# A change to a kernel

A Trainium2 kernel in raw Bass. Each change is traced through the code before it is run; then its result is given, and at the end why.

## The inputs

From the reference program:

~~~python
D_MODEL = 1024
BATCH = 1
SEQ = 256
DEPTH = 1
N_META = 16
CONV_W = D_MODEL // 2
CONV_GROUPS = 8
LRU_W = D_MODEL // 2
LRU_HEADS = 8
D_MIX = CONV_W + LRU_W
D_IN = 2 * CONV_W + 2 * LRU_W
CONV_K = 31
LRU_CONV_K = 4
RG_C = 8.0
N_EXPERTS = 32
TOP_K = 4
D_EXPERT = D_MODEL
SWIGLU_ALPHA = 1.702
SWIGLU_LIMIT = 7.0
NORM_EPS = 1e-6
LN_EPS = 1e-5
kernel_name = "hymba_conformer_rglru_moe_block"
_drawn_inputs = setup_inputs
def setup_inputs(seed: int = 0) -> dict:
    key = jax.random.key(seed)
    ks = jax.random.split(key, 24)
    f32 = jnp.float32
    L = DEPTH
    nrm = lambda k, shape, fan_in: jax.random.normal(k, shape, f32) * (fan_in ** -0.5)
    small = lambda k, shape, s=0.02: jax.random.normal(k, shape, f32) * s
    blk = LRU_W // LRU_HEADS
    u = jax.random.uniform(ks[14], (L, LRU_W), f32, 0.9, 0.999)
    a0 = u ** (1.0 / RG_C)
    lam = jnp.log(a0) - jnp.log1p(-a0)
    return {
        "x": jax.random.normal(ks[0], (BATCH, SEQ, D_MODEL), f32),
        "meta_tokens": jax.random.normal(ks[1], (N_META, D_MODEL), f32),
        "g_mix": 1.0 + small(ks[2], (L, D_MODEL)),
        "w_in": nrm(ks[3], (L, D_MODEL, D_IN), D_MODEL),
        "conv_dw_w": nrm(ks[4], (L, CONV_K, CONV_W), CONV_K),
        "conv_dw_b": small(ks[5], (L, CONV_W)),
        "conv_ln_g": 1.0 + small(ks[6], (L, CONV_W)),
        "conv_ln_b": small(ks[7], (L, CONV_W)),
        "lru_conv_w": nrm(ks[8], (L, LRU_CONV_K, LRU_W), LRU_CONV_K),
        "lru_conv_b": small(ks[9], (L, LRU_W)),
        "lru_wa": nrm(ks[10], (L, LRU_HEADS, blk, blk), blk),
        "lru_ba": small(ks[11], (L, LRU_W)),
        "lru_wx": nrm(ks[12], (L, LRU_HEADS, blk, blk), blk),
        "lru_bx": small(ks[13], (L, LRU_W)),
        "lru_lambda": lam,
        "w_out": nrm(ks[15], (L, D_MIX, D_MODEL), D_MIX),
        "g_ffn": 1.0 + small(ks[16], (L, D_MODEL)),
        "w_router": nrm(ks[17], (L, D_MODEL, N_EXPERTS), D_MODEL),
        "b_router": small(ks[18], (L, N_EXPERTS), 0.01),
        "w_gate_up": nrm(ks[19], (L, N_EXPERTS, D_MODEL, 2 * D_EXPERT), D_MODEL),
        "b_gate_up": small(ks[20], (L, N_EXPERTS, 2 * D_EXPERT)),
        "w_down": nrm(ks[21], (L, N_EXPERTS, D_EXPERT, D_MODEL), D_EXPERT),
        "b_down": small(ks[22], (L, N_EXPERTS, D_MODEL)),
        "g_final": 1.0 + small(ks[23], (D_MODEL,)),
    }
def setup_inputs(seed=0):
    import zlib
    import numpy as np
    out = dict(_drawn_inputs(seed))
    spreads = {}
    factors = {'lru_ba': 14.985, 'lru_bx': 10.75, 'b_gate_up': 5.563, 'b_down': 6.398, 'g_final': 8.45}
    for name, (base, spread) in spreads.items():
        noise = np.random.default_rng([zlib.crc32(name.encode()), seed]).standard_normal(out[name].shape)
        drawn = base * np.exp(spread * noise) if base else spread * noise
        out[name] = __import__('jax').numpy.asarray(drawn.astype(out[name].dtype))
    for name, factor in factors.items():
        out[name] = (out[name] * factor).astype(out[name].dtype)
    return out
~~~

## The kernel

This version passes the check below. Parts that the changes do not touch are left out, as marked.

~~~python
import concourse.bass as bass
from concourse import mybir
from concourse.alu_op_type import AluOpType as ALU
from contextlib import ExitStack
import numpy as np
f32 = mybir.dt.float32
bf16 = mybir.dt.bfloat16
i32 = mybir.dt.int32
ACT = mybir.ActivationFunctionType
AX = mybir.AxisListType
P = 128
D = 1024
KD = D // P
META = 16
SEQ = 256
T = META + SEQ
TT = SEQ // P
# ... lines 18 to 23 left out
NE = 32
TOPK = 4
F2 = 2 * D
# ... lines 27 to 37 left out
GP = 4
PK = KD // GP
C_ID, C_SLOT = 0, P
# ... lines 41 to 44 left out
C_COLS = C_THRC + 1
# ... lines 46 to 59 left out
def build(nc, x, meta, g_mix, w_in, cdw, cdb, clg, clb, lcw, lcb, lwa, lba, lwx, lbx, lam,
          w_out, g_ffn, w_router, b_router, w_gu, b_gu, w_dn, b_dn, g_final, const, out):
    ctx = ExitStack()
    with ctx:
        def sb(name, cols, dt=f32):
            return ctx.enter_context(nc.sbuf_tensor(name, [P, cols], dt))
        def sem(name):
            return ctx.enter_context(nc.semaphore(name))
        gu_ring = ctx.enter_context(nc.sbuf_tensor("gu_ring", [P, 2, KD, F2], f32))
        dn_ring = ctx.enter_context(nc.sbuf_tensor("dn_ring", [P, 2, KD, D], f32))
        xh = ctx.enter_context(nc.sbuf_tensor("xh", [P, TT, D], f32))
# ... lines 71 to 74 left out
        cst = sb("cst", C_COLS)
# ... lines 76 to 82 left out
        ident = cst[:, C_ID:C_ID + P]
# ... lines 84 to 116 left out
        xn = xh
        hT = xT[:, :, META:]
        xglu = reg3[:, 0:512]
        xgT = xglu.rearrange("p (k s) -> p k s", k=KD)
        xgn = reg3[:, 512:1024]
        actT = reg3[:, 1024:1536]
        sigm = actT
        gT = reg3[:, 1536:1792]
        wonehot = reg3[:, 1792:2048].rearrange("p (t s) -> p t s", t=TT)
        onehot = reg3[:, 2048:2176].rearrange("p (t s) -> p t s", t=TT)
        lin = reg4[:, 0:512]
        actv = lin
        yv = reg4[:, 512:1024]
# ... lines 130 to 180 left out
        std2, rstd2 = tiny[:, 28:30], tiny[:, 30:32]
# ... lines 182 to 188 left out
        bank += [ctx.enter_context(nc.psum_tensor(f"bank{i}", [P, 512], f32)) for i in range(4, 8)]
        accb = [[bank[0], bank[1]], [bank[2], bank[3]]]
        gub = [bank[4], bank[5]]
        tb, db = bank[6], bank[7]
        lgn = bank[5][:, 0:2 * (NE + 1)].rearrange("p (t e) -> p t e", t=TT)
        def tap_sum(c, i):
            return bank[4 + c][:, SEQ * i:SEQ * (i + 1)]
        def first_part(i):
            return (db if i % 2 else tb)[:, P * (i // 2):P * (i // 2 + 1)]
        def hacc(d):
            return bank[d % 4][:, SEQ * (d // 4):SEQ * (d // 4 + 1)]
        def col(v, c):
# ... lines 201 to 211 stand in the diff
        guh_in = [[sem(f"guh_in{s}_{j}") for j in range(2)] for s in range(2)]
        dq_in = [[sem(f"dq_in{s}_{j}") for j in range(4)] for s in range(2)]
        dh_in = [[sem(f"dh_in{s}_{j}") for j in range(2)] for s in range(2)]
        dw_in = [sem("dw_in0"), sem("dw_in1")]
        gu_used = [sem("gu_used0"), sem("gu_used1")]
        row_in, row_used = [sem(f"row_in{j}") for j in range(GP)], sem("row_used")
        dn_used = sem("dn_used")
        wout_used = sem("wout_used")
        dv = sem("dve_step")
# ... lines 221 to 234 left out
        rt2_ok, rinv2_ok, back_ps, xn_ok = sem("rt2_ok"), sem("rinv2_ok"), sem("back_ps"), sem("xn_ok")
        ex_in, ex_ok, mask_ok, pos_ps = sem("ex_in"), sem("ex_ok"), sem("mask_ok"), sem("pos_ps")
        x_dve, x_pe, fx_ok, q_ok = sem("x_dve"), sem("x_pe"), sem("fx_ok"), sem("q_ok")
        oh_ok, gath_ps, xg_ok = sem("oh_ok"), sem("gath_ps"), sem("xg_ok")
        xgc_ok, xgT_ps = sem("xgc_ok"), sem("xgT_ps")
        first_ps, first_ok, sqs_ok = sem("first_ps"), sem("first_ok"), sem("sqs_ok")
# ... lines 241 to 248 stand in the diff
        gu_v = w_gu[0].rearrange("e (p k) n -> e p (k n)", p=P)
        dn_v = w_dn[0].rearrange("e (p k) n -> e p (k n)", p=P)
        def gu_slot(s, j):
            return gu_ring[:, s, PK * j:PK * (j + 1), :].rearrange("p k n -> p (k n)")
        def gu_rows(e, j):
            return gu_v[e, :, PK * F2 * j:PK * F2 * (j + 1)]
# ... lines 255 to 266 left out
        def win_at(p):
            if p < 2:
                return gu_ring[:, 0, p, :].rearrange("p (k b n) -> p k b n", k=KD, b=2)
            first = p - p % 2
            both = gu_ring[:, 0, first:first + 2, :].rearrange("p a f -> p (a f)").rearrange("p (k b n) -> p k b n", k=KD, b=2)
            return both[:, :, :, P * (p % 2):P * (p % 2 + 1)]
        def win_sem(p, b):
            return win_in[p if p < 2 else 1 + p // 2][b]
        vec_rows = [(V_CW, 16, cdw[0, 0:16, :]), (V_CW + 16, TAPS - 16, cdw[0, 16:TAPS, :]), (V_CB, 1, cdb), (V_LG, 1, clg), (V_LB, 1, clb), (V_LW, LTAPS, lcw[0]),
                    (V_LCB, 1, lcb), (V_BA, 1, lba), (V_BX, 1, lbx)]
# ... lines 277 to 283 stand in the diff
                piece = win_at(p)
                for b in (1, 0):
                    k = 4 if b and not p else 0
                    if k:
                        sp.dma_start(piece[:, 0:k, b, :], w_in_v[:, 0:k, 2 * (p // CC) + b, p % CC, :]).then_inc(win0_in, 16)
# ... lines 289 to 302 left out
            def first_load(j):
                sp.dma_start(gu_slot(1, j), gu_rows(0, j)).then_inc(gu_in[1][j], 16)
# ... lines 305 to 316 left out
            sp.dma_start(cst[:, P:], const[:, P:C_COLS]).then_inc(cst_in, 16)
            sp.dma_start(tri, const[:, C_TRI:]).then_inc(cst_in, 16)
# ... lines 319 to 326 left out
            for b in range(2):
                sp.dma_start(tails[64 + 32 * b:96 + 32 * b, :], b_dn[0, :, 512 * b:512 * b + 512]).then_inc(tail_in, 16)
            sp.dma_start(gfin_rows, g_final.rearrange("(b n) -> b n", b=2)).then_inc(gfin_in, 16)
            def gu_quarters(s, e, free):
                for j in range(GP):
                    sp.wait_ge(gu_used[s], free[j])
                    sp.dma_start(gu_slot(s, j), gu_rows(e, j)).then_inc(gu_in[s][j], 16)
            def gu_single_rows(e):
                for j in range(GP):
                    k = PK * j
                    if j == 0:
                        for b in range(2):
                            sp.wait_ge(row_used, b + 1)
                            sp.dma_start(half_row(gu_ring[:, 1, 0, :], b), half_row(gu_v[e, :, 0:F2], b)).then_inc(row_in[0], 16)
                    else:
                        sp.wait_ge(row_used, j + 2)
                        sp.dma_start(gu_ring[:, 1, k, :], gu_v[e, :, F2 * k:F2 * (k + 1)]).then_inc(row_in[j], 16)
                    sp.wait_ge(gu_used[1], j + 1)
                    sp.dma_start(gu_ring[:, 1, k + 1, :], gu_v[e, :, F2 * (k + 1):F2 * (k + 2)]).then_inc(gu_in[1][j], 16)
            def gu_part(s, e, free, j):
                sp.wait_ge(gu_used[s], free + j)
# ... lines 348 to 351 left out
            def dn_load(s, e, done):
                sp.wait_ge(dn_used, done + 1)
                sp.dma_start(dn_slot(s, 0, 4), dn_rows(e, 0, 4)).then_inc(dh_in[s][0], 16)
                sp.wait_ge(y_ps, done + 1)
                sp.dma_start(dn_slot(s, 4, 8), dn_rows(e, 4, 8)).then_inc(dh_in[s][1], 16)
            def dn_whole(s, e, done):
                sp.wait_ge(y_ps, done + 1)
                sp.dma_start(dn_slot(s, 0, KD), dn_rows(e, 0, KD)).then_inc(dw_in[s], 16)
            def dn_piece(s, e, a, b, done):
                sp.dma_start(dn_slot(s, a, b), dn_rows(e, a, b)).then_inc(done, 16)
# ... lines 362 to 364 left out
            def second_load(j):
                sp.dma_start(gu_slot(0, j), gu_rows(1, j)).then_inc(gu_in[0][j], 16)
# ... lines 367 to 375 left out
            sp.wait_ge(tri_ok, 2)
# ... lines 377 to 380 left out
            dn_piece(1, 0, 4, 6, dq_in[1][2])
            sp.wait_ge(h_ps, KD)
            dn_piece(1, 0, 6, 8, dq_in[1][3])
            gu_single_rows(2)
# ... lines 385 to 398 stand in the diff
            dn_load(0, 5, 3)
            with sp.Fori(3, NE // 2 - 2) as g:
# ... lines 401 to 410 left out
            sp.wait_ge(dn_used, NE - 3)
            dn_piece(1, NE - 2, 0, 2, dq_in[1][0])
            dn_piece(1, NE - 2, 2, 4, dq_in[1][1])
            sp.wait_ge(y_ps, NE - 3)
            dn_piece(1, NE - 2, 4, 6, dq_in[1][2])
            dn_piece(1, NE - 2, 6, 8, dq_in[1][3])
            sp.wait_ge(dn_used, NE - 2)
# ... lines 418 to 420 left out
            sp.wait_ge(y_ps, NE - 2)
# ... lines 422 to 431 left out
            for i, (t, b) in enumerate(((0, 0), (0, 1), (1, 1))):
                h = slice(512 * b, 512 * b + 512)
                sp.wait_ge(out_ok, i + 1)
                sp.dma_start(out[0, t * P:(t + 1) * P, h], outb[:, t, h]).then_inc(out_done, 16)
            sp.wait_ge(out_done, 32 * TT)
# ... lines 437 to 493 left out
        def _(act):
# ... lines 495 to 555 left out
            def lru_rx(c):
# ... lines 557 to 560 left out
                nc.scalar.activation(rx[:, c, 3:3 + T], bank[b][:, 0:T], ACT.Copy).then_inc(zx_act, 1)
                act.wait_ge(zx_act, c + 1)
                nc.scalar.activation(lu[:, c, :], rx[:, c, 0:T], ACT.Identity, scale=col(V_LW, c), bias=col(V_LCB, c)).then_inc(tap_act, 1)
# ... lines 564 to 575 left out
            nc.scalar.activation(lnr, bank[5][:, 0:SEQ], ACT.Sqrt, scale=1.0 / CW, bias=ln_eps).then_inc(lns_ok, 1)
            def lru_gate(c):
                act.wait_ge(lg_ps, c + 1)
                nc.scalar.activation(ltau[:, c, :], bank[6 - 2 * (c % 2)][:, 0:T], ACT.Tanh, scale=0.5, bias=hba[:, c:c + 1]).then_inc(lg_act, 1)
                nc.scalar.activation(li[:, c, :], bank[7 - 2 * (c % 2)][:, 0:T], ACT.Tanh, scale=0.5, bias=hbx[:, c:c + 1]).then_inc(lg_act, 1)
                act.wait_ge(lg_act, 3 * c + 1)
                nc.scalar.activation(ltau[:, c, :], ltau[:, c, :], ACT.Tanh, scale=sp2[:, c:c + 1], bias=sp2[:, c:c + 1]).then_inc(lg_act, 1)
                act.wait_ge(lg_act, 3 * c + 3)
                nc.scalar.activation(lr[:, c, :], ltau[:, c, :], ACT.Identity, bias=one_col).then_inc(lr_act, 1)
# ... lines 585 to 588 left out
            for c in range(CC):
                act.wait_ge(yn_ok, c + 1)
                nc.scalar.activation(yc[:, c, :], yc[:, c, :], ACT.Silu, bias=col(V_LB, c), scale=col(V_LG, c)).then_inc(mixc_ok, 1)
# ... lines 592 to 598 left out
            for c in range(CC):
                act.wait_ge(rinv_ok, c + 1)
                nc.scalar.activation(rx[:, c, 0:T], lr[:, c, :], ACT.Identity, scale=2.0, bias=minus_one).then_inc(la_act, 1)
# ... lines 602 to 605 left out
            nc.scalar.activation(std2, lgn[:, :, NE], ACT.Sqrt, scale=1.0 / D, bias=eps_col).then_inc(rt2_ok, 1)
            act.wait_ge(rinv2_ok, 1)
            for c in (slice(0, 2), slice(2, 4)):
                for i, (b, t) in enumerate(((0, 0), (0, 1), (1, 0), (1, 1))):
                    act.wait_ge(back_ps, i + 1)
                    nc.scalar.activation(xn[:, t, :].rearrange("q (h c p) -> q h c p", h=2, c=4)[:, :, c, 64 * b:64 * b + 64],
                                         accb[t][b][:, :].rearrange("q (p c h) -> q h c p", c=4, h=2)[:, :, c, :], ACT.Copy,
                                         scale=rstd2[:, t:t + 1]).then_inc(xn_ok, 1)
# ... lines 614 to 619 stand in the diff
            def expert(n):
                act.wait_ge(glu_ok, n + 1)
                nc.scalar.activation(sigm, xglu, ACT.Sigmoid, scale=1.702).then_inc(sg_ok, 1)
# ... lines 623 to 633 stand in the diff
                act.wait_ge(glu_ok, n + 1)
                nc.scalar.activation(out, xglu, ACT.Sigmoid, scale=1.702).then_inc(sg_ok, 1)
            def gates_copy(n):
# ... lines 637 to 650 stand in the diff
            gates_copy(NE - 1)
            act.wait_ge(q_ok, 1)
            n_x = act.value_load(qi[0:1, XCOLS:XCOLS + 1], min_val=0, max_val=XCOLS - 1)
            with act.If(n_x > 0):
                gather_copy(NE)
# ... lines 656 to 658 left out
            def square(t):
                nc.scalar.activation(sqb[:, t, :], pair[t][:, :], ACT.Square, accum_out=ssq3[:, t:t + 1]).then_inc(fin_sq, 1)
            def root(t):
                act.wait_ge(fin_sq, t + 1)
                nc.scalar.activation(rstd3[:, t:t + 1], ssq3[:, t:t + 1], ACT.Sqrt, scale=1.0 / D, bias=eps_col).then_inc(rt3_ok, 1)
            act.wait_ge(bd_ps, 2)
            square(0)
            root(0)
            act.wait_ge(bd_ps, 4)
            act.wait_ge(fin_ev, 1)
            square(1)
            root(1)
            act.wait_ge(inv3_ok, 2)
            nc.scalar.activation(outb[:, 1, 0:512], outb[:, 1, 0:512], ACT.Copy, scale=rstd3[:, 1:2]).then_inc(out_act, 1)
            act.wait_ge(out_act, 1)
            act.dma_start(out[0, P:2 * P, 0:512], outb[:, 1, 0:512]).then_inc(out_done, 16)
        @block.vector
        def _(v):
            step = [0]
            def link(ins):
                step[0] += 1
                ins.then_inc(dv, 1)
                v.wait_ge(dv, step[0])
            def mark(ins):
                step[0] += 1
                ins.then_inc(dv, 1)
# ... lines 685 to 696 left out
            v.wait_ge(x_in[0], 16)
            V.tensor_tensor_reduce(out=sq_scr[:, 0:D], in0=xh[:, 0, :], in1=xh[:, 0, :], scale=1.0, scalar=0.0,
                                   op0=ALU.mult, op1=ALU.add, accum_out=ssq[:, 0:1]).then_inc(sq0_ok, 1)
# ... lines 700 to 805 left out
            for c in range(CC):
                V.scalar_tensor_tensor(yc[:, c, :], bank[4][:, 0:SEQ], -1.0 / CW, yc[:, c, :], ALU.mult, ALU.add).then_inc(xc_ok, 1)
            for c in range(1, CC):
                v.wait_ge(sq2_ok, c + 1)
                V.tensor_tensor(lnr, lnsq[:, 0, :] if c == 1 else lnr, lnsq[:, c, :], ALU.add).then_inc(sqs_ok, 1)
# ... lines 811 to 832 left out
            for d in range(KD):
                v.wait_ge(h_ps, d + 1)
                V.tensor_tensor(hT[:, d, :], hacc(d), hT[:, d, :], ALU.add).then_inc(h_ok, 1)
            for b in range(4):
                ins = V.tensor_copy(selt[b * NE:(b + 1) * NE, 0:NE], ident[b * NE:(b + 1) * NE, b * NE:(b + 1) * NE])
# ... lines 838 to 840 left out
            select(0)
            v.wait_ge(lgp_ps, 4)
# ... lines 843 to 851 stand in the diff
            V.tensor_tensor(mask0, lg[:, :, 0:1], v4, ALU.is_ge).then_inc(mask_ok, 1)
            v.wait_ge(mask_ok, 1)
# ... lines 854 to 864 left out
            def chosen():
                link(V.scalar_tensor_tensor(eq, ceq, float(TOPK), eq, ALU.is_le, ALU.mult))
                V.tensor_tensor(mask[:, :, :], gt[:, :, :], eq, ALU.add).then_inc(mask_ok, 1)
                V.tensor_tensor(ex[:, :, :], lg[:, :, :], mx[:, :, 0:1].to_broadcast([P, TT, NE]), ALU.subtract).then_inc(ex_in, 1)
            c9 = slice(0, CAND)
            def gathered(n):
                v.wait_ge(xgT_ps, n + 1)
                V.tensor_tensor(xgT[:, :, :], tb[:, :].rearrange("p (k s) -> p k s", k=KD),
                                gffn[:, :].unsqueeze(2).to_broadcast([P, KD, SLOTS]), ALU.mult).then_inc(xg_ok, 1)
            def first_gathered(i):
                k = 2 * i
# ... lines 876 to 890 stand in the diff
            link(V.reciprocal(den[:, :, :], den[:, :, :]))
            link(V.tensor_tensor(gatet[:, :, 0:NE], ex[:, :, :], den[:, :, 0:1].to_broadcast([P, TT, NE]), ALU.mult))
            def over_64():
                v.wait_ge(x_pe, 1)
                V.tensor_scalar(fx[c9, 0:1], db[c9, 0:1], cst[c9, C_THRC:C_THRC + 1], None, ALU.is_gt)
                V.tensor_scalar(fxb, db[c9, 0:1], cst[c9, C_THRC:C_THRC + 1], None, ALU.is_gt).then_inc(x_dve, 1)
            def list_places():
                v.wait_ge(x_pe, 2)
                V.tensor_copy(fx[c9, 1:2], db[c9, 1:2]).then_inc(fx_ok, 1)
                for i in range(3):
                    r = slice(NE * i, NE * i + NE)
                    V.tensor_copy(rr[r, :].rearrange("p (j e) -> p j e", j=4), ident[r, r].unsqueeze(1).to_broadcast([NE, 4, NE]))
                v.wait_ge(fx_ok, 1)
                V.tensor_scalar(sel96, cst[c9, C_IOTA:C_IOTA + XCOLS], fx[c9, 1:2], fx[c9, 0:1], ALU.is_equal, ALU.mult).then_inc(x_dve, 1)
# ... lines 905 to 911 stand in the diff
                    ins = V.tensor_scalar(wonehot[:, t, :].rearrange("p (h s) -> p h s", h=2), slot_no.unsqueeze(1).to_broadcast([P, 2, SLOTS]), post[:, t, bass.ds(n, 1)], gatet[:, t, bass.ds(n, 1)], ALU.is_equal, ALU.mult)
                ins.then_inc(oh_ok, 1)
                if between:
                    between()
                v.wait_ge(gu_used[s], freed)
                def half(a, b):
                    return a.rearrange("p (k q) -> p k q", k=4)[:, :, 64 * b:64 * b + 64]
                for b in range(2):
                    glu_v = gub[b][:, :].rearrange("p (q k two) -> p two k q", k=4, two=2)
                    ins = V.tensor_scalar(half(xglu, b), glu_v[:, 0], 7.0, None, ALU.min)
                ins.then_inc(glu_ok, 1)
                for b in range(2):
                    glu_v = gub[b][:, :].rearrange("p (q k two) -> p two k q", k=4, two=2)
                    ins = V.tensor_scalar(half(lin, b), glu_v[:, 1], 7.0, -7.0, ALU.min, ALU.max)
# ... lines 926 to 935 stand in the diff
            def freed_even(g):
                return g * 2 + 6
            def freed_odd(g):
                return g * 2 + 4
# ... lines 940 to 946 stand in the diff
            def list_copies():
                v.wait_ge(x_pe, 3)
                V.tensor_copy(postT, tb[0:NE, 0:SEQ])
                V.tensor_copy(gateT[64:128, :], tb[64:128, SEQ:2 * SEQ])
                V.tensor_copy(sel32, db[0:NE, 0:XCOLS])
                V.tensor_copy(sel32b, db[top32, 0:XCOLS])
                V.tensor_copy(selt[:, NE:], db[:, XCOLS:2 * XCOLS])
                V.tensor_copy(qi[0:1, :], db[0:1, 2 * XCOLS:3 * XCOLS + 1]).then_inc(x_dve, 1)
# ... lines 955 to 972 left out
            v.wait_ge(y_ps, NE)
            V.tensor_copy(yv, tb[:, :]).then_inc(y_ok, 1)
# ... lines 975 to 983 left out
            def gained(t, b):
                h = slice(512 * b, 512 * b + 512)
                V.tensor_tensor(outb[:, t, h], accb[t][b][:, :], gfin[b], ALU.mult).then_inc(fin_ev, 1)
            def inverse(t):
                v.wait_ge(rt3_ok, t + 1)
                V.reciprocal(rstd3[:, t:t + 1], rstd3[:, t:t + 1]).then_inc(inv3_ok, 1)
            def finished(t, b):
                h = slice(512 * b, 512 * b + 512)
                v.wait_ge(inv3_ok, t + 1)
                V.scalar_tensor_tensor(outb[:, t, h], accb[t][b][:, :], rstd3[:, t:t + 1], gfin[b], ALU.mult, ALU.mult).then_inc(out_ok, 1)
            v.wait_ge(bd_ps, 4)
# ... lines 995 to 1001 left out
        def _(pe):
            mm = nc.tensor.matmul
            def keep_busy(b, n):
                for _ in range(n):
# ... lines 1006 to 1013 stand in the diff
                if t == TT - 1:
                    pe.wait_ge(meta_in, 16)
                    for k in range(KD):
                        nc.tensor.transpose(bank[k][:, 0:META], metah[:, k * P:(k + 1) * P], ident[0:META, 0:META])
                    pe.wait_ge(x_in[t], 16)
# ... lines 1019 to 1033 left out
            def z_half(p, b):
                first = b
                if p == 0 and first:
                    pe.wait_ge(win0_in, 16)
# ... lines 1038 to 1147 left out
            turned_back(0, 1)
            turned_back(1, 1)
            def places(n, m):
# ... lines 1151 to 1159 stand in the diff
            def gather(n, after):
                pe.wait_ge(oh_ok, after)
                for t in range(TT):
                    for h in range(2):
                        ins = mm(tb[64 * h:64 * h + 64, :], onehot[:, t, :], xn[:, t, 512 * h:512 * h + 512],
# ... lines 1165 to 1171 stand in the diff
            def first_gather(i, halves=range(2)):
                for h in halves:
                    for t in range(TT):
                        ins = mm(first_part(i)[:, SLOTS * h:SLOTS * (h + 1)], xn[:, t, 512 * h + P * i:512 * h + P * (i + 1)],
                                 onehot[:, t, :], start=(h == 0 and t == 0), stop=True, skip_group_check=True)
# ... lines 1177 to 1198 stand in the diff
            first_gather(1, (0,))
            c9 = slice(0, CAND)
            def combine(n, last=False, tiles=range(TT)):
                pe.wait_ge(y_ok, n + 1)
                for t in tiles:
                    for h in range(2):
                        ins = mm(accb[t][h][:, :], gT[64 * h:64 * h + 64, t * P:(t + 1) * P], yv[64 * h:64 * h + 64, :],
# ... lines 1206 to 1215 stand in the diff
                for j in range(KD):
                    if before is None and j in (0, 2, 4):
                        pe.wait_ge(first_ok, j // 2 + 1)
                    if before is None and j == 6:
                        pe.wait_ge(xg_ok, 1)
                    if halves and j % 4 == 0:
# ... lines 1222 to 1228 stand in the diff
                            ins = mm(gub[b][64 * h:64 * h + 64, :], xgT[:, j, :],
                                     of_half(gu_ring[:, s, j, 1024 * b:1024 * b + 1024], h),
                                     start=False, stop=(j == KD - 1))
                        if rows_out and j == 0 and b == 0:
# ... lines 1233 to 1239 stand in the diff
            def gates_turned(n):
                pe.wait_ge(gu_read, n + 1)
                for t in range(TT):
# ... lines 1243 to 1264 stand in the diff
                ins.then_inc(y_ps, 1)
            def dn_halves(s, loads):
                return {0: (dh_in[s][0], loads * 16), 4: (dh_in[s][1], loads * 16)}
            def expert_up(n, s, loads, before, hooks=(), before_turn=None, before_down=None, tiles=range(TT), **pieces):
                gate_up(n, s, loads, before, hooks, **pieces)
                if before_turn:
                    before_turn()
                gather(n + 1, n * 2 + 3)
# ... lines 1273 to 1279 stand in the diff
            def expert(n, s, loads, before, loaded, down_with=None, **extra):
                expert_up(n, s, loads, before, **extra)
                down(n, s, loaded, **(down_with or {}))
            def list_places():
                pe.wait_ge(x_dve, 1)
                pe.wait_ge(y_ok, LIST * 2)
                mm(db[c9, 1:2], tri_b[c9, 0:CAND], fxb, start=True, stop=True).then_inc(x_pe, 1)
            def wait_list():
                pe.wait_ge(x_dve, 3)
            def add_b_down():
                pe.wait_ge(tail_in, 32)
# ... lines 1291 to 1295 left out
            def list_counts():
                pe.wait_ge(x_dve, 2)
                pe.wait_ge(y_ok, LIST * 2 + 1)
# ... lines 1299 to 1306 left out
                mm(db[0:1, 3 * XCOLS:3 * XCOLS + 1], fx[c9, 0:1], ones[c9, 0:1], start=True, stop=True).then_inc(x_pe, 1)
            def list_tables():
                pe.wait_ge(y_ok, LIST * 2 + 2)
# ... lines 1310 to 1318 left out
            def gain_rows():
                pe.wait_ge(gfin_in, 16)
                pe.wait_ge(y_ok, LIST * 2 + 3)
# ... lines 1322 to 1326 left out
            def two_experts(g, first=None, then=None):
                expert(g * 2, 1, g - 2, g * 2 - 1, {0: (dw_in[1], (g - 2) * 16)}, halves=True, **(first or {}))
# ... lines 1329 to 1347 stand in the diff
                act_turned(NE - 1)
            def combine_30():
                combine(NE - 2)
                pe.wait_ge(oh_ok, 2 * NE)
                gates_turned(NE - 1)
# ... lines 1353 to 1359 stand in the diff
                gather(NE, 2 * NE + 1)
# ... lines 1361 to 1367 stand in the diff
def kernel(**inputs):
    import numpy as _np
# ... lines 1370 to 1385 left out
~~~

## The check

Each version is built for the chip and then run in the instruction-level simulator with its race detector on. The run must end, and the outputs must be finite and agree with the reference within bounds. A version can fail by a data race, a semaphore race, a deadlock, NaN or inf, wrong values, a read of memory that it has not written, or a refusal by the build. The simulator fills memory that was never written with NaN and refuses most reads of bytes that still belong to an earlier tile. The race detector takes semaphore waits and drains, with what follows from them, as order. Queue order serves between TensorE's matmuls and transposes, except in the row-tile case below; on another engine it does not order a compute instruction's write after an earlier compute instruction's read, whatever the distance. It also counts as data races, when nothing orders them, two engines on one PSUM bank and 32-partition quadrant, reads included; two matmuls from different row tiles of one tiling mode into one bank and quadrant; and two Pool instructions in which different Q7 cores both read or both write the same 16 partitions, the cores being counted from each operand's start partition. A wait on an engine's compute instruction covers its earlier compute instructions. Most reads of SBUF or PSUM bytes last written under another tensor's name are refused, padding included.

## Change 1, to the kernel above

~~~diff
--- before.py
+++ after.py
@@ -201,11 +201,11 @@
             return colv[:, c * NV + v:c * NV + v + 1]
         def gcol(k):
             return colv[:, CC * NV + k:CC * NV + k + 1]
-        id_in, x_in, meta_in = sem("id_in"), [sem("x_in0"), sem("x_in1")], sem("meta_in")
+        x_in, meta_in = [sem("x_in0"), sem("x_in1")], sem("meta_in")
         g_in, lam_in, vec_in, cst_in = sem("g_in"), sem("lam_in"), sem("vec_in"), sem("cst_in")
         tri_ok, selb_ok = sem("tri_ok"), sem("selb_ok")
         lruw_in, route_in, bgu_in = sem("lruw_in"), sem("route_in"), sem("bgu_in")
-        win0_in = sem("win0_in")
+        win0_in, row3_in = sem("win0_in"), sem("row3_in")
         win_in = [[sem(f"win_in{p}_{b}") for b in range(2)] for p in range(2 + (KD - 2) // 2)]
         wout_in = [sem(f"wout_in{j}") for j in range(4)]
         gu_in = [[sem(f"gu_in{s}_{j}") for j in range(GP)] for s in range(2)]
@@ -241,8 +241,8 @@
         glu_ok, gu_read, sg_ok, act_ok = sem("glu_ok"), sem("gu_read"), sem("sg_ok"), sem("act_ok")
         gT_ps, gT_ok, aT_ps, aT_ok = sem("gT_ps"), sem("gT_ok"), sem("aT_ps"), sem("aT_ok")
         y_ps, y_ok = sem("y_ps"), sem("y_ok")
-        tail_in, gfin_in, fin_dve, fin_sq, fin_ev, bd_ps, ms3_ok, rt3_ok, inv3_ok, out_ok, out_act, out_done = (
-            sem(n) for n in ("tail_in", "gfin_in", "fin_dve", "fin_sq", "fin_ev", "bd_ps", "ms3_ok", "rt3_ok", "inv3_ok",
+        tail_in, gfin_in, fin_sq, fin_ev, bd_ps, rt3_ok, inv3_ok, out_ok, out_act, out_done = (
+            sem(n) for n in ("tail_in", "gfin_in", "fin_sq", "fin_ev", "bd_ps", "rt3_ok", "inv3_ok",
                              "out_ok", "out_act", "out_done"))
         w_in_v = w_in[0].rearrange("(k p) (b c n) -> p k b c n", p=P, b=4, c=CC)
         w_out_v = w_out[0].rearrange("(k p) n -> p k n", p=P)
@@ -277,7 +277,7 @@
         block = ctx.enter_context(nc.Block())
         @block.sync
         def _(sp):
-            sp.dma_start(cst[:, C_ID:C_ID + P], const[:, C_ID:C_ID + P]).then_inc(id_in, 16)
+            sp.dma_start(cst[:, C_ID:C_ID + P], const[:, C_ID:C_ID + P]).then_inc(g_in, 16)
             for t in range(TT):
                 sp.dma_start(xh[:, t, :], x[0, t * P:(t + 1) * P, :]).then_inc(x_in[t], 16)
             def win_single(p):
@@ -385,14 +385,25 @@
             for k in range(2):
                 sp.wait_ge(row_used, GP + 2 + k)
                 dn_piece(1, 2, k, k + 1, dq_in[1][0])
+            sp.wait_ge(row_used, GP + 4)
+            dn_piece(1, 2, 4, 6, dq_in[1][2])
             sp.wait_ge(dn_used, 1)
             dn_piece(1, 2, 2, 4, dq_in[1][1])
-            sp.wait_ge(row_used, GP + 4)
-            dn_piece(1, 2, 4, 6, dq_in[1][2])
             sp.wait_ge(y_ps, 1)
             dn_piece(1, 2, 6, 8, dq_in[1][3])
-            gu_quarters(0, 3, (1, 2, 3, 4))
-            dn_load(0, 3, 1)
+            sp.wait_ge(row_used, GP + 5)
+            sp.dma_start(gu_ring[:, 0, 0, :], gu_v[3, :, 0:F2]).then_inc(row3_in, 16)
+            sp.wait_ge(gu_used[0], 1)
+            sp.dma_start(gu_ring[:, 0, 1, :], gu_v[3, :, F2:2 * F2]).then_inc(gu_in[0][0], 16)
+            for j in range(1, GP):
+                sp.wait_ge(gu_used[0], j + 1)
+                sp.dma_start(gu_slot(0, j), gu_rows(3, j)).then_inc(gu_in[0][j], 16)
+            for j in range(4):
+                if j % 2:
+                    sp.wait_ge(*((dn_used, 2), (y_ps, 2))[j // 2])
+                else:
+                    sp.wait_ge(row_used, GP + 6 + j // 2)
+                dn_piece(0, 3, 2 * j, 2 * j + 2, dq_in[0][j])
             gu_quarters(1, 4, (5, 6, 7, 8))
             dn_load(1, 4, 2)
             gu_load(0, 5, 5)
@@ -614,6 +625,8 @@
             act.wait_ge(ex_in, 1)
             for t in range(TT):
                 nc.scalar.activation(ex[:, t, :], ex[:, t, :], ACT.Exp, scale=rstd2[:, t:t + 1]).then_inc(ex_ok, 1)
+            act.wait_ge(first_ps, 3)
+            nc.scalar.activation(xgn[:, 256:512], db[:, 256:512], ACT.Copy).then_inc(xgc_ok, 1)
             def gather_copy(n):
                 act.wait_ge(gath_ps, n)
                 nc.scalar.activation(xgn, tb[:, :], ACT.Copy).then_inc(xgc_ok, 1)
@@ -623,11 +636,21 @@
                 gather_copy(n + 1)
                 act.wait_ge(gT_ps, n + 1)
                 nc.scalar.activation(gT, gub[1][:, 0:SEQ], ACT.Copy).then_inc(gT_ok, 1)
-                act.wait_ge(aT_ps, n + 1)
+                act.wait_ge(aT_ps, n + 2)
                 nc.scalar.activation(actT, gub[0][:, :], ACT.Copy).then_inc(aT_ok, 1)
                 act.wait_ge(y_ps, n + 1)
                 nc.scalar.activation(yv, db[:, :], ACT.Copy).then_inc(y_ok, 1)
-            expert(0)
+            act.wait_ge(glu_ok, 1)
+            nc.scalar.activation(sigm, xglu, ACT.Sigmoid, scale=1.702).then_inc(sg_ok, 1)
+            gather_copy(1)
+            act.wait_ge(gT_ps, 1)
+            nc.scalar.activation(gT, gub[1][:, 0:SEQ], ACT.Copy).then_inc(gT_ok, 1)
+            act.wait_ge(aT_ps, 1)
+            nc.scalar.activation(actT[:, 0:256], gub[0][:, 0:256], ACT.Copy).then_inc(aT_ok, 1)
+            act.wait_ge(aT_ps, 2)
+            nc.scalar.activation(actT[:, 256:512], gub[0][:, 256:512], ACT.Copy).then_inc(aT_ok, 1)
+            act.wait_ge(y_ps, 1)
+            nc.scalar.activation(yv, db[:, :], ACT.Copy).then_inc(y_ok, 1)
             with act.Fori(1, NE - 2) as n:
                 expert(n)
             def sigmoid(n, out=sigm):
@@ -637,14 +660,14 @@
                 act.wait_ge(gT_ps, n + 1)
                 nc.scalar.activation(gT, gub[1][:, 0:SEQ], ACT.Copy).then_inc(gT_ok, 1)
             def act_copy(n):
-                act.wait_ge(aT_ps, n + 1)
+                act.wait_ge(aT_ps, n + 2)
                 nc.scalar.activation(actT, gub[0][:, :], ACT.Copy).then_inc(aT_ok, 1)
             sigmoid(NE - 2)
             gather_copy(NE - 1)
             gates_copy(NE - 2)
             act_copy(NE - 2)
             sigmoid(NE - 1, last_sigm)
-            act.wait_ge(aT_ps, NE)
+            act.wait_ge(aT_ps, NE + 1)
             nc.scalar.activation(last_actT, gub[0][:, :], ACT.Copy).then_inc(aT_ok, 1)
             act.wait_ge(y_ps, NE - 1)
             nc.scalar.activation(yv, db[:, :], ACT.Copy).then_inc(y_ok, 1)
@@ -843,9 +866,9 @@
             V.tensor_copy(lgT, bank[4][:, 0:SEQ]).then_inc(lgT_ok, 1)
             v.wait_ge(route_in, 48)
             v.wait_ge(rt2_ok, 1)
-            V.reciprocal(rstd2, std2).then_inc(rinv2_ok, 1)
             for t in range(TT):
                 link(V.scalar_tensor_tensor(lg[:, t, :], brow, std2[:, t:t + 1], lgn[:, t, 0:NE], ALU.mult, ALU.add))
+            V.reciprocal(rstd2, std2).then_inc(rinv2_ok, 1)
             for t in range(TT):
                 link(V.max(mx[:, t, :], lg[:, t, :]))
             v4 = mx[:, :, TOPK - 1:TOPK]
@@ -876,15 +899,15 @@
                 return V.tensor_tensor(xgT[:, k:k + 2, :], first_part(i).rearrange("p (k s) -> p k s", k=2),
                                        gffn[:, k:k + 2].unsqueeze(2).to_broadcast([P, 2, SLOTS]), ALU.mult)
             for i in range(3):
-                v.wait_ge(first_ps, i + 1)
+                v.wait_ge(first_ps, (1, 2, 4)[i])
                 first_gathered(i).then_inc(first_ok, 1)
                 if i == 0:
                     chosen()
+            v.wait_ge(xgT_ps, 1)
+            first_gathered(3).then_inc(xg_ok, 1)
             v.wait_ge(pos_ps, 2)
             v.wait_ge(mask_ok, 2)
             link(filled(NE, mask[:, :, :]))
-            v.wait_ge(xgT_ps, 1)
-            first_gathered(3).then_inc(xg_ok, 1)
             v.wait_ge(ex_ok, TT)
             link(V.tensor_tensor(ex[:, :, :], ex[:, :, :], mask[:, :, :], ALU.mult))
             link(V.tensor_reduce(den[:, :, 0], ex[:, :, :], axis=AX.X, op=ALU.add))
@@ -905,7 +928,7 @@
                 v.wait_ge(x_dve, 2)
                 V.tensor_scalar(thr96, sel96, cst[c9, C_THRC:C_THRC + 1], -1.0, ALU.mult, ALU.mult).then_inc(fx_ok, 1)
             base = step[0]
-            def expert(n, s, freed, between=None, more=True, sigm=sigm):
+            def expert(n, s, freed, between=None, more=True, sigm=sigm, split=False):
                 if more:
                     one_hot(n + 1)
                 for t in range(TT):
@@ -926,10 +949,13 @@
                 ins.then_inc(gu_read, 1)
                 v.wait_ge(gu_read, n + 1)
                 v.wait_ge(glu_ok, n + 1)
-                V.scalar_tensor_tensor(lin, lin, 1.0, xglu, ALU.add, ALU.mult).then_inc(dv, 1)
-                v.wait_ge(dv, n + (base + 1))
-                v.wait_ge(sg_ok, n + 1)
-                V.tensor_tensor(actv, lin, sigm, ALU.mult).then_inc(act_ok, 1)
+                parts = (slice(0, 256), slice(256, 512)) if split else (slice(0, 512),)
+                for c in parts:
+                    ins = V.scalar_tensor_tensor(lin[:, c], lin[:, c], 1.0, xglu[:, c], ALU.add, ALU.mult)
+                    ins.then_inc(dv, 1)
+                    v.wait_ge(dv, n + (base + (2 if c is parts[-1] else 1)))
+                    v.wait_ge(sg_ok, n + 1)
+                    V.tensor_tensor(actv[:, c], lin[:, c], sigm[:, c], ALU.mult).then_inc(act_ok, 1)
                 if more:
                     select(n + 1)
                     gathered(n + 1)
@@ -940,7 +966,7 @@
             def two_experts(g, **first):
                 expert(g * 2, 1, freed_even(g), **first)
                 expert(g * 2 + 1, 0, freed_odd(g))
-            expert(0, 1, 4, between=over_64)
+            expert(0, 1, 4, between=over_64, split=True)
             expert(1, 0, 4)
             with v.Fori(1, LIST) as g:
                 two_experts(g)
@@ -1006,8 +1032,7 @@
                     mm(b[:, 0:P], ones[:, :], ones[:, :], start=True, stop=True)
             pe.wait_ge(set_ok, 1)
             keep_busy(bank[6], 9)
-            pe.wait_ge(id_in, 16)
-            pe.wait_ge(g_in, 32)
+            pe.wait_ge(g_in, 48)
             nc.tensor.transpose(bank[7][:, 512 - NG:512], grow, ident[0:NG, 0:NG]).then_inc(g_ps, 1)
             pe.wait_ge(x_in[0], 16)
             for t in range(TT):
@@ -1151,9 +1176,9 @@
                 mm(bank[6][:, 0:n], tri_b[:, :], m[:, 0, 0:n], start=True, stop=True)
                 mm(bank[6][:, n:2 * n], ones_b[:, :], m[:, 0, 0:n], start=False, stop=False, skip_group_check=True)
                 mm(bank[6][:, n:2 * n], tri_b[:, :], m[:, 1, 0:n], start=False, stop=True, skip_group_check=True).then_inc(pos_ps, 1)
-            def bias(n):
+            def bias(n, banks=range(2)):
                 pe.wait_ge(selb_ok, n + 1)
-                for b in range(2):
+                for b in banks:
                     for h in range(2):
                         r = slice(32 * (2 * b + h), 32 * (2 * b + h) + NE)
                         mm(gub[b][64 * h:64 * h + 64, :], selb[r, :], bgu[r, :], start=True, stop=False)
@@ -1165,7 +1190,7 @@
                                  start=(t == 0), stop=(t == TT - 1))
                 ins.then_inc(gath_ps, 1)
             def turn_gathered(n):
-                pe.wait_ge(xgc_ok, n)
+                pe.wait_ge(xgc_ok, n + 1)
                 for c in range(4):
                     ins = nc.tensor.transpose(tb[:, c * P:(c + 1) * P], xgn[:, c * P:(c + 1) * P], ident)
                 ins.then_inc(xgT_ps, 1)
@@ -1177,22 +1202,31 @@
                 return ins
             def second_part():
                 first_gather(1, (1,)).then_inc(first_ps, 1)
-            def third_part():
+            def gather_rest():
                 pe.wait_ge(xn_ok, 8)
-                first_gather(2).then_inc(first_ps, 1)
-            def fourth_part():
+                pe.wait_ge(first_ok, 2)
+                for t in range(TT):
+                    for h in range(2):
+                        ins = mm(db[64 * h:64 * h + 64, 256:512], onehot[:, t, :], xn[:, t, 512 * h + 256:512 * h + 512],
+                                 start=(t == 0), stop=(t == TT - 1))
+                ins.then_inc(first_ps, 1)
+            def turn_rest():
+                pe.wait_ge(xgc_ok, 1)
+                nc.tensor.transpose(first_part(2), xgn[:, 256:384], ident).then_inc(first_ps, 1)
+                nc.tensor.transpose(first_part(3), xgn[:, 384:512], ident).then_inc(xgT_ps, 1)
+            def all_places():
                 pe.wait_ge(mask_ok, 2)
                 places(NE, mask)
-                first_gather(3).then_inc(xgT_ps, 1)
             def counts():
                 for b in range(EXTRA):
                     for t in range(TT):
                         ins = mm(db[b * NE:(b + 1) * NE, 0:1], mask[:, t, :], ones_b[:, 0:1], start=(t == 0), stop=(t == TT - 1))
                 ins.then_inc(x_pe, 1)
+            pe.wait_ge(tri_ok, 2)
+            bias(0, (0,))
             pe.wait_ge(mask_ok, 1)
-            pe.wait_ge(tri_ok, 2)
             places(1, mask0)
-            bias(0)
+            bias(0, (1,))
             pe.wait_ge(xn_ok, 4)
             pe.wait_ge(oh_ok, 1)
             first_gather(0).then_inc(first_ps, 1)
@@ -1206,10 +1240,10 @@
                                  start=False, stop=True, skip_group_check=True)
                         if last:
                             ins.then_inc(bd_ps, 1)
-            def gate_up(n, s, loads, before, hooks=(), halves=False, freed=4, rows_out=False, rows_in=False):
+            def gate_up(n, s, loads, before, hooks=(), halves=False, freed=4, rows_out=False, rows_in=False, row_0=None, first_used=False):
                 if before is not None:
                     pe.wait_ge(gT_ok, n)
-                    pe.wait_ge(aT_ok, n)
+                    pe.wait_ge(aT_ok, n + 1)
                     bias(n)
                 if before is not None:
                     pe.wait_ge(xg_ok, n + 1)
@@ -1222,7 +1256,9 @@
                         pe.wait_ge(guh_in[s][j // 4], loads * 16)
                     if rows_in and j % PK == 0:
                         pe.wait_ge(row_in[j // PK], 16 if j else 32)
-                    if not halves and j % PK == (PK - 1 if rows_in else 0):
+                    if row_0 and j == 0:
+                        pe.wait_ge(*row_0)
+                    if not halves and j % PK == (PK - 1 if rows_in or (row_0 and j < PK) else 0):
                         pe.wait_ge(gu_in[s][j // PK], loads * 16)
                     for b in range(2):
                         for h in range(2):
@@ -1233,7 +1269,7 @@
                             ins.then_inc(row_used, 1)
                     if j % freed == freed - 1:
                         ins.then_inc(gu_used[s], 1)
-                    elif rows_out:
+                    elif rows_out or (first_used and j == 0):
                         ins.then_inc(row_used, 1)
                     if j in hooks:
                         hooks[j]()
@@ -1243,22 +1279,34 @@
                     ins = nc.tensor.transpose(gub[1][:, t * P:(t + 1) * P], wonehot[:, t, :], ident)
                 ins.then_inc(gT_ps, 1)
             def act_turned(n):
-                pe.wait_ge(act_ok, n + 1)
+                pe.wait_ge(act_ok, n + 2)
                 for c in range(4):
                     ins = nc.tensor.transpose(gub[0][:, c * P:(c + 1) * P], actv[:, c * P:(c + 1) * P], ident)
                 ins.then_inc(aT_ps, 1)
-            def down(n, s, loaded, first=False, hooks=(), a=actT, out=db):
-                pe.wait_ge(aT_ok, n + 1)
-                for k in range(KD):
+            def first_turned():
+                pe.wait_ge(act_ok, 1)
+                for c in range(2):
+                    ins = nc.tensor.transpose(gub[0][:, c * P:(c + 1) * P], actv[:, c * P:(c + 1) * P], ident)
+                ins.then_inc(aT_ps, 1)
+            def second_turned():
+                pe.wait_ge(act_ok, 2)
+                for c in range(2, 4):
+                    ins = nc.tensor.transpose(gub[0][:, c * P:(c + 1) * P], actv[:, c * P:(c + 1) * P], ident)
+                ins.then_inc(aT_ps, 1)
+            def down(n, s, loaded, order=range(KD), used=(), hooks=(), a=actT, out=db):
+                pe.wait_ge(aT_ok, n + (2 if order[1] == 1 else 1))
+                for i, k in enumerate(order):
                     if k in loaded:
                         pe.wait_ge(*loaded[k])
+                    if k == 2 and order[1] != 1:
+                        pe.wait_ge(aT_ok, n + 2)
                     at = (k % 4) * P + (k // 4) * SLOTS
                     for h in range(2):
                         ins = mm(out[64 * h:64 * h + 64, :], a[:, at:at + SLOTS], dn_ring[:, s, k, 512 * h:512 * h + 512],
-                                 start=(k == 0), stop=(k == KD - 1))
+                                 start=(i == 0), stop=(i == KD - 1))
                     if k == 3:
                         ins.then_inc(dn_used, 1)
-                    if first and k in (0, 1, 5):
+                    if k in used:
                         ins.then_inc(row_used, 1)
                     if k in hooks:
                         hooks[k]()
@@ -1273,7 +1321,10 @@
                 if before is not None:
                     combine(before, tiles=tiles)
                 gates_turned(n)
-                act_turned(n)
+                if before is None:
+                    first_turned()
+                else:
+                    act_turned(n)
                 turn_gathered(n + 1)
                 if before_down:
                     before_down()
@@ -1329,19 +1380,19 @@
                 expert(g * 2 + 1, 0, g - 1, g * 2, {0: (dw_in[0], (g - 2) * 16)}, halves=True, **(then or {}))
             def quarters(s, counts):
                 return {2 * j: (dq_in[s][j], n * 16) for j, n in enumerate(counts) if n}
-            expert(0, 1, 1, None, quarters(1, (1, 0, 1, 1)), freed=PK, rows_out=True, down_with=dict(first=True), hooks={0: second_part, 2: third_part, 4: fourth_part, 6: counts})
-            expert(1, 0, 1, 0, quarters(0, (1, 0, 1, 1)), freed=PK)
+            expert(0, 1, 1, None, quarters(1, (1, 0, 1, 1)), freed=PK, rows_out=True, down_with=dict(order=(0, 4, 1, 5, 2, 6, 3, 7), used=(0, 1, 5), hooks={4: second_turned}), hooks={0: second_part, 1: gather_rest, 2: turn_rest, 4: all_places, 6: counts})
+            expert(1, 0, 1, 0, quarters(0, (1, 0, 1, 1)), freed=PK, first_used=True, down_with=dict(used=(1, 5)))
             expert(2, 1, 2, 1, quarters(1, (3, 1, 2, 2)), freed=PK, rows_in=True)
-            expert(3, 0, 2, 2, dn_halves(0, 1))
+            expert(3, 0, 2, 2, quarters(0, (2, 1, 2, 2)), row_0=(row3_in, 16))
             mid = KD // 2
             expert(4, 1, 3, 3, dn_halves(1, 1), hooks={mid: list_places})
-            expert(5, 0, 1, 4, dn_halves(0, 2), halves=True, hooks={mid: list_counts}, before_turn=wait_list)
+            expert(5, 0, 1, 4, dn_halves(0, 1), halves=True, hooks={mid: list_counts}, before_turn=wait_list)
             two_experts(LIST + 1, dict(hooks={mid: list_tables}, before_turn=wait_tables),
                         dict(hooks={mid: gain_rows}, before_turn=wait_gain))
             with pe.Fori(LIST + 2, NE // 2 - 2) as g:
                 two_experts(g)
             expert(NE - 4, 1, 4, NE - 5, dn_halves(1, 2))
-            expert(NE - 3, 0, 3, NE - 4, dn_halves(0, 3))
+            expert(NE - 3, 0, 3, NE - 4, dn_halves(0, 2))
             def combine_29():
                 combine(NE - 3, tiles=(0,))
             def turn_31():
@@ -1353,7 +1404,7 @@
             expert_up(NE - 2, 1, 5, NE - 3, hooks={5: combine_29}, tiles=(1,))
             gate_up(NE - 1, 0, 4, NE - 2)
             down(NE - 2, 1, quarters(1, (4, 2, 3, 3)), hooks={5: turn_31})
-            down(NE - 1, 0, {0: (dq_in[0][0], 32), 1: (row_in[1], 32), 2: (dq_in[0][1], 16), 4: (dq_in[0][2], 32), 6: (dq_in[0][3], 32), 7: (row_in[2], 32)},
+            down(NE - 1, 0, {0: (dq_in[0][0], 48), 1: (row_in[1], 32), 2: (dq_in[0][1], 32), 4: (dq_in[0][2], 48), 6: (dq_in[0][3], 48), 7: (row_in[2], 32)},
                  hooks={1: combine_30}, a=last_actT, out=tb)
             n_x = pe.value_load(qi[0:1, XCOLS:XCOLS + 1], min_val=0, max_val=XCOLS - 1)
             with pe.If(n_x > 0):
@@ -1361,7 +1412,7 @@
                 turn_gathered(NE)
                 with pe.Fori(0, n_x) as q:
                     expert_up(q + NE, 0, q + (NE // 2 - 3), q + (NE - 1), halves=True)
-                    down(q + NE, 0, dn_halves(0, q + 4))
+                    down(q + NE, 0, dn_halves(0, q + 3))
                     pe.wait_ge(y_ok, q + (NE + 1))
             pe.wait_ge(gT_ok, NE)
             combine(NE - 1, last=True)
~~~

### Trace

1. The hunks in diff order.
 - `id_in` is dropped and the identity load counts on `g_in`; `row3_in` is new; `fin_dve` and `ms3_ok` go.
 - SP: the expert 2 down pieces are reordered. Expert 3's gate rows split off row 0 (`row3_in`), and its down weights come as four pieces on `dq_in[0]`.
 - ACT: a new copy of `db[:,256:512]` to `xgn`, expert 0's `actT` copied in halves, `aT_ps` waits up by one.
 - DVE: `reciprocal` into `rstd2` moved, `first_ps` waits 1, 2, 4, `first_gathered(3)` earlier, expert 0 split in halves.
 - PE: `g_in` 48; `bias(0)` by bank; `gather_rest`, `turn_rest`, `all_places`; `first_turned`/`second_turned`; a `down` order; counts on `xgc_ok`, `act_ok`, `aT_ok`, `dq_in`, `dh_in`.

2. `g_in`. The passing code waited for 32 from two loads; a third gives 48, and `pe.wait_ge(g_in, 48)` needs all of them. The Trainium skill (DMA page) says that only the full count proves data landed, and 48 is full. Any other wait on `g_in` is in left-out lines.

3. Early `bias(0, (0,))`. It writes bank 4 before `mask_ok`. Can DVE still be reading `bank[4]` in `V.tensor_copy(lgT, ...)`? `mask_ok` 1 needs `lg`, which needs `lgn` in bank 5, which PE must have issued earlier on its own queue or the passing code would hang. The names say that it comes from `lgT`, after `lgT_ok`; that PE wait is left out. Bank 5 is written only after `mask_ok` 1, after DVE's reads of `lgn` and ACT's `Sqrt`, which `rt2_ok` orders.

4. `reciprocal` moved. `std2` is only read by the `lg` operations; `rstd2` is other columns (30:32). ACT waits `rinv2_ok` before `xn` and `Exp`. Nothing before the new place needs it.

5. `gather_rest` at hook 1. It writes `db[:,256:512]`. Does DVE still read `db`? `first_part(1)` is `db[:,0:128]`, and `pe.wait_ge(first_ok, 2)` follows that read. `first_ps` becomes 1, 2 (hook 0), 3. ACT waits 3, reads `db`, and sets `xgc_ok` 1. PE writes only `gub` at j=2 meanwhile; DVE's next `db` read waits for `xgT_ps` 1. So bank 7 has one user at a time.

6. `turn_rest` at hook 2 waits `xgc_ok` 1, then transposes into `tb[:,128:256]` (`first_ps` 4) and `db[:,128:256]` (`xgT_ps` 1). `tb` was last read by `first_gathered(0)`, covered by `first_ok` 2. DVE then reads `tb` while PE writes `db`, which are different banks. `all_places` rewrites bank 6 after j=4, which waited `first_ok` 3; `counts` rewrites `db` after j=6, which waited `xg_ok` 1.
 Values: `xgn[64h+s, 256+c]` holds column 512h+256+c of `xn`; its transpose puts partition c at column 64h+s, as `first_gather(2)` did, and 384:512 matches i=3.

7. Does this chain hang? DVE does `first_gathered(0)`, `chosen` (`ex_in`, `mask_ok` 2), then `first_gathered(1)` (`first_ok` 2). ACT passes `ex_in`, then needs `first_ps` 3; its eight `xn` copies are earlier. PE reaches `all_places` after `first_ok` 3, with `mask_ok` 2 set; DVE waits `pos_ps` 2 after `xgT_ps` 1, the same order as PE's. It runs forward. `one_hot(1)` overwrites `onehot` only after `xgT_ps` 1, hence after `gather_rest`.

8. Shifted counts. `xgc_ok` has one extra, so `turn_gathered(1)` waits 2 and `turn_gathered(NE)` waits NE+1. `act_ok`: expert 0 gives 2, so expert n reaches n+2. `aT_ps` and `aT_ok` do likewise: expert 1 waits 3, expert 31 waits `aT_ps` 33 = NE+1, and `gate_up(n)` waits `aT_ok` n+1. `dv`: expert 0 waits base+1 then base+2; expert 1 waits base+3, its real value. Any use in left-out lines cannot be judged.

9. The split halves. `sigm` and `actT` are the same bytes. May ACT overwrite what DVE still reads? ACT writes `actT[:,0:256]` after `aT_ps` 1, which follows `act_ok` 1, when DVE has finished that half of `sigm`; DVE still reads only 256:512. The second half is written after `aT_ps` 2, which follows `act_ok` 2.
 Bank 4: `second_turned` writes `gub[0]` while ACT might read columns 0:256. It runs at hook 4 inside `down`, whose head waits `aT_ok` 1, so that read is over.

10. `down` order 0,4,1,5,2,6,3,7. Columns `at` are 0, 64, 128, 192 for the first four, all in the first half; k=2 waits `aT_ok` 2. The hook for `second_turned` fires after k=4, before k=2, so no cycle. `start` at i=0 and `stop` at i=7 are right. The transposes go to bank 4, not the open group in `db`.

11. SP on slot 1. `row_used`: gate-up gives 5 (j=0 twice, then 2, 4, 6); down gives 6 at k=0, 7 at k=1, 8 at k=5. Rows 0 and 1 load after 6 and 7; rows 4 and 5 after 8 (k=4 came earlier); rows 2 and 3 after `dn_used` 1, set at k=3 behind k=2; rows 6 and 7 after `y_ps` 1. The tensor engine page states that matmuls complete in program order, so each count covers the earlier reads.

12. SP on slot 0. Expert 1's `first_used` gives `row_used` 9 at j=0, then k=1 gives 10 and k=5 gives 11. SP waits 9 for row 0, `gu_used[0]` 1 for row 1, 2..4 for the rest. Down pieces wait 10, `dn_used` 2, 11, `y_ps` 2: rows 0–1, 2–3, 4–5, 6–7 are free at each.
 Expert 3 waits `row3_in` 16 at j=0, `gu_in[0][0]` 32 at j=1, and `gu_in[0][1]` 32 at j=2. `dq_in[0]` reaches (32,16,32,32), matching `(2,1,2,2)`; the last expert's waits become 48, 32, 48, 48. `dh_in[0]` loses one load, so expert 5 waits for 1, expert 29 for 2 and the extra experts for q+3. SP blocks on nothing that expert 1 itself still needs.

13. `xgn[:,256:512]` as a newly early write: `reg3`'s earlier readers are partly left out, but `first_ps` 3 follows `xn_ok` 8 and `first_ok` 2, after the mixing products. `gather_copy(1)` rewrites it after `gath_ps` 1, behind PE's transposes. All operands are legal: ACT reads PSUM into SBUF, PE writes fp32 PSUM.

14. Weighing. No fault was followed to its end. The riskiest new access is `second_turned` into bank 4 beside ACT's half copy, closed by `pe.wait_ge(aT_ok, n + (2 if order[1] == 1 else 1))` at the head of `down`. What doubt remains sits in left-out lines that use the shifted semaphores. The forecast is a pass.

Verdict before the run: it passes the check (chance of passing: 86 in 100).

### Result

The version passed the check. It also gave the right result on a Trainium2 chip.

## Why change 1 passed

A near version failed with a semaphore race:

~~~text
SemaphoreRace: PE (I-2438) waits for semaphore $156 row_in0 >= 32, which can be met by SP (I-123) (incremented it to 16), SP (I-125) (incremented it to 32) and also by SP (I-125) (incremented it to 32), SP (I-151) (incremented it to 48): on hardware the wait may pass after either.
~~~

From that version to this one:

~~~diff
--- before.py
+++ after.py
@@ -202,9 +202,9 @@
         def gcol(k):
             return colv[:, CC * NV + k:CC * NV + k + 1]
-        id_in, x_in, meta_in = sem("id_in"), [sem("x_in0"), sem("x_in1")], sem("meta_in")
+        x_in, meta_in = [sem("x_in0"), sem("x_in1")], sem("meta_in")
         g_in, lam_in, vec_in, cst_in = sem("g_in"), sem("lam_in"), sem("vec_in"), sem("cst_in")
         tri_ok, selb_ok = sem("tri_ok"), sem("selb_ok")
         lruw_in, route_in, bgu_in = sem("lruw_in"), sem("route_in"), sem("bgu_in")
-        win0_in = sem("win0_in")
+        win0_in, row3_in = sem("win0_in"), sem("row3_in")
         win_in = [[sem(f"win_in{p}_{b}") for b in range(2)] for p in range(2 + (KD - 2) // 2)]
         wout_in = [sem(f"wout_in{j}") for j in range(4)]
@@ -278,5 +278,5 @@
         @block.sync
         def _(sp):
-            sp.dma_start(cst[:, C_ID:C_ID + P], const[:, C_ID:C_ID + P]).then_inc(id_in, 16)
+            sp.dma_start(cst[:, C_ID:C_ID + P], const[:, C_ID:C_ID + P]).then_inc(g_in, 16)
             for t in range(TT):
                 sp.dma_start(xh[:, t, :], x[0, t * P:(t + 1) * P, :]).then_inc(x_in[t], 16)
@@ -393,5 +393,5 @@
             dn_piece(1, 2, 6, 8, dq_in[1][3])
             sp.wait_ge(row_used, GP + 5)
-            sp.dma_start(gu_ring[:, 0, 0, :], gu_v[3, :, 0:F2]).then_inc(row_in[0], 16)
+            sp.dma_start(gu_ring[:, 0, 0, :], gu_v[3, :, 0:F2]).then_inc(row3_in, 16)
             sp.wait_ge(gu_used[0], 1)
             sp.dma_start(gu_ring[:, 0, 1, :], gu_v[3, :, F2:2 * F2]).then_inc(gu_in[0][0], 16)
@@ -1033,6 +1033,5 @@
             pe.wait_ge(set_ok, 1)
             keep_busy(bank[6], 9)
-            pe.wait_ge(id_in, 16)
-            pe.wait_ge(g_in, 32)
+            pe.wait_ge(g_in, 48)
             nc.tensor.transpose(bank[7][:, 512 - NG:512], grow, ident[0:NG, 0:NG]).then_inc(g_ps, 1)
             pe.wait_ge(x_in[0], 16)
@@ -1385,5 +1384,5 @@
             expert(1, 0, 1, 0, quarters(0, (1, 0, 1, 1)), freed=PK, first_used=True, down_with=dict(used=(1, 5)))
             expert(2, 1, 2, 1, quarters(1, (3, 1, 2, 2)), freed=PK, rows_in=True)
-            expert(3, 0, 2, 2, quarters(0, (2, 1, 2, 2)), row_0=(row_in[0], 48))
+            expert(3, 0, 2, 2, quarters(0, (2, 1, 2, 2)), row_0=(row3_in, 16))
             mid = KD // 2
             expert(4, 1, 3, 3, dn_halves(1, 1), hooks={mid: list_places})
~~~

The place where this version could most easily break is the early load of expert 3's gate row 0. SP issues it at `sp.wait_ge(row_used, GP + 5)`, that is 9, which PE reaches at j=0 of expert 1's gate-up, before expert 2 has run.

Expert 2, with `rows_in=True`, still waits `pe.wait_ge(row_in[j // PK], 16 if j else 32)`: 32 on `row_in[0]`, filled by its two half-row loads. In the near version the row 0 load also incremented `row_in[0]`. Nothing made it wait for PE's pass of that 32, nor for the two half-row loads to land, so three loads of 16 could be in flight on one semaphore. The message says exactly this: the wait for 32 can be met by I-123 and I-125, or by I-125 and I-151 (to 48); I-151 is the row 0 load, which expert 3 awaited there with `row_0=(row_in[0], 48)`.

Here `sp.dma_start(gu_ring[:, 0, 0, :], gu_v[3, :, 0:F2]).then_inc(row3_in, 16)` has a semaphore of its own, awaited by `row_0=(row3_in, 16)`. The DMA page gives the rule: two DMAs in flight on one semaphore can meet a wait before the earlier one has landed.

`g_in` also gains a load, but `pe.wait_ge(g_in, 48)` asks for all three increments.

The trace in hindsight. The forecast was right. Step 12 decided it, but only by totals: "Expert 3 waits `row3_in` 16 at j=0" is true, yet it does not ask why the load needs its own semaphore while `row_in[0]` awaits 32. Step 14 named `second_turned` in bank 4 as the riskiest access, not this load. Step 2 did apply the full-count rule to `g_in`. Steps 2, 3, 8 and 13 rested partly on left-out lines: other waits on `g_in`, PE's wait before bank 4 is reused, other uses of shifted counts, earlier readers of `reg3`. The pass settles these for the simulator, and the right result on the chip agrees for that run.

To carry over. When a change issues a DMA earlier, check whether its semaphore still has a pending wait for a lower count from earlier DMAs; if nothing orders the new load after that wait or after the completion of the loads that it counts, the count is ambiguous.
